# A change to a kernel

A Trainium2 kernel in raw Bass. Each change is traced through the code before it is run; then its result is given, and at the end why.

## The inputs

From the reference program:

~~~python
D_MODEL = 1024
BATCH = 1
SEQ = 256
DEPTH = 2
DEC_BATCH = 8
DEC_SEQ = 4
PAST_LEN = 2048
PAGE_SIZE = 128
N_BRANCH = 4
BRANCH_WIDTH = D_MODEL // N_BRANCH
EPS = 1e-6
GLA_HEADS = 4
GLA_HEAD_K = BRANCH_WIDTH // GLA_HEADS // 2
GLA_HEAD_V = BRANCH_WIDTH // GLA_HEADS
GLA_GATE_RANK = 16
GLA_GATE_TAU = 16.0
GLA_CHUNK = 32
MLA_HEADS = 4
MLA_NOPE_DIM = 64
MLA_ROPE_DIM = 32
MLA_V_DIM = BRANCH_WIDTH // MLA_HEADS
MLA_Q_LORA = 256
MLA_KV_LORA = 128
ROPE_THETA = 10000.0
Q_BLOCK = 128
RWKV_HEADS = 4
RWKV_HEAD = BRANCH_WIDTH // RWKV_HEADS
RWKV_DECAY_LORA = 64
RWKV_A_LORA = 64
RWKV_GATE_LORA = 128
RWKV_LN_EPS = 64e-5
MLSTM_HEADS = 4
MLSTM_HEAD_QK = BRANCH_WIDTH // MLSTM_HEADS
MLSTM_HEAD_V = BRANCH_WIDTH // MLSTM_HEADS
MLSTM_CHUNK = 64
MEM_LEN = 256
CA_HEADS = 4
CA_HEAD_DIM = D_MODEL // CA_HEADS
D_FF = 2816
CONV_W = 3
GLA_SIZES = (GLA_HEADS * GLA_HEAD_K, GLA_HEADS * GLA_HEAD_K, GLA_HEADS * GLA_HEAD_V, GLA_GATE_RANK, GLA_HEADS * GLA_HEAD_V)
~~~

The reference program's inputs, by name, type and shape:

~~~text
x_prompt: float32 [1, 256, 1024]
x_sample: float32 [8, 4, 1024]
mem_prompt: float32 [1, 256, 1024]
cache_ckv: float32 [2, 160, 128, 128]
cache_kpe: float32 [2, 160, 128, 32]
page_table: int32 [8, 16]
cache_mem_k: float32 [2, 8, 256, 4, 256]
cache_mem_v: float32 [2, 8, 256, 4, 256]
state_gla: float32 [2, 8, 4, 32, 64]
state_rwkv: float32 [2, 8, 4, 64, 64]
state_rwkv_shift: float32 [2, 8, 1024]
state_mlstm_c: float32 [2, 8, 4, 64, 64]
state_mlstm_n: float32 [2, 8, 4, 64]
state_mlstm_m: float32 [2, 8, 4]
state_conv: float32 [2, 8, 2, 2816]
norm_pre_mix: float32 [2, 1024]
norm_post_mix: float32 [2, 1024]
norm_pre_ca: float32 [2, 1024]
norm_post_ca: float32 [2, 1024]
norm_pre_ffn: float32 [2, 1024]
norm_post_ffn: float32 [2, 1024]
w_in: float32 [2, 1024, 7352]
gla_w_gate2: float32 [2, 16, 128]
gla_b_gate: float32 [2, 128]
gla_norm: float32 [2, 64]
mla_norm_q: float32 [2, 256]
mla_norm_kv: float32 [2, 128]
mla_w_uq: float32 [2, 256, 384]
mla_w_uk: float32 [2, 4, 128, 64]
mla_w_uv: float32 [2, 4, 128, 64]
rwkv_mu: float32 [2, 1024]
rwkv_w0: float32 [2, 256]
rwkv_w2: float32 [2, 64, 256]
rwkv_a0: float32 [2, 256]
rwkv_a2: float32 [2, 64, 256]
rwkv_g2: float32 [2, 128, 256]
rwkv_k_k: float32 [2, 256]
rwkv_k_a: float32 [2, 256]
rwkv_r_k: float32 [2, 4, 64]
rwkv_ln_w: float32 [2, 256]
rwkv_ln_b: float32 [2, 256]
mlstm_i_bias: float32 [2, 4]
mlstm_f_bias: float32 [2, 4]
mlstm_norm: float32 [2, 256]
w_branch: float32 [2, 4, 256, 1024]
w_out: float32 [2, 1024, 1024]
ca_norm_mem: float32 [2, 1024]
ca_w_q: float32 [2, 1024, 1024]
ca_w_k: float32 [2, 1024, 1024]
ca_w_v: float32 [2, 1024, 1024]
ca_w_o: float32 [2, 1024, 1024]
ffn_w_up: float32 [2, 1024, 5632]
ffn_conv_w: float32 [2, 3, 2816]
ffn_conv_b: float32 [2, 2816]
ffn_w_down: float32 [2, 2816, 1024]
~~~

## The kernel

This version passes the check below. Parts that the changes do not touch are left out, as marked.

~~~python
from contextlib import ExitStack
import numpy as np
import concourse.bass as bass
from concourse import mybir
F32 = mybir.dt.float32
I32 = mybir.dt.int32
ALU = mybir.AluOpType
ACT = mybir.ActivationFunctionType
AX = mybir.AxisListType
P = 128
D = 1024
KD = D // P
L = 2
TP, NB, TS = 256, 8, 4
# ... lines 15 to 76 left out
    tiles, at = [], 0
# ... lines 78 to 163 left out
for _n, _names in (
# ... lines 165 to 168 left out
        (4, "ca_max_s ca_p_s ca_pn_s ca_pt_s ca_pts ml_b ml_e ml_s ml_w mla_max_s mla_maxt mla_nm mla_ols mla_os mla_ot mla_p_s mla_pt_s "
# ... lines 170 to 187 left out
EACH.update({f"kv_full_pool{b}": 16 * POOL_PAGES[b] for b in range(NB)})
def program(nc, t_in, t_out):
    with ExitStack() as ctx:
# ... lines 191 to 199 left out
        def at(name, n=1):
            return S(name), n + PLACE.get(name, 0) + now[0] * EACH[SERIES.get(name, name)]
        def before(name, n=1):
# ... lines 203 to 220 left out
        ps = ctx.enter_context(nc.psum_tensor("banks", [P, 8, 512], F32))
# ... lines 222 to 435 left out
            def __init__(self, eng, chain):
                self.eng, self.chain, self.n = eng, chain, {}
            def __call__(self, ins, signal=None):
                name = SERIES.get(signal or self.chain, signal or self.chain)
                self.n[name] = self.n.get(name, 0) + 1
                own = self.n[name] - now[0] * EACH.get(name, 0)
                assert signal not in PLACE or 0 < own - PLACE[signal] <= TIMES[name], signal
                assert name == self.chain or 0 < own <= EACH[name], (name, own)
                ins.then_inc(S(name), 1)
                self.eng.wait_ge(S(name), self.n[name])
        dq = {}
        def dma(eng, name, dst, src):
            dq[name] = dq.get(name, 0) + 16
            eng.dma_start(dst, src).then_inc(S(name), 16)
        def dram(layer, name, group=t_in):
            return group[name][layer]
        def page_numbers(eng, b, parts):
            return [(p, eng.value_load(pages[0:1, b * PAGES + p:b * PAGES + p + 1], min_val=0, max_val=POOL - 1))
                    for p in range(PAGES) if p % 4 in parts]
        def cache(eng, layer, b, numbers, full="kv_full"):
            for p, page in numbers:
                src = t_in["pool"][layer, bass.ds(page, 1)].rearrange("g p a -> (g p) a")
                eng.dma_start(kv[b][p % 4][:, p // 4, :], src).then_inc(S(f"{full}{b}"), 16)
        with nc.Block() as block:
            @block.sync
            def _(sp):
                for k in range(KD):
                    sp.dma_start(X[:, k, :], t_in["x"][:, k, :]).then_inc(S(f"load_x{k}"), 16)
                sp.dma_start(pages[:, :], t_in["pages"]).then_inc(S("load_pages"), 16)
                for layer in range(L):
                    now[0] = layer
                    def slot(s):
                        if s >= RING:
                            sp.wait_ge(*at("gemm_done", slot_done(s - RING)))
                        elif layer:
                            sp.wait_ge(*before("gemm_done", slot_done(next(r for r in range(NSLOT - RING, NSLOT) if r % RING == s))))
                        sp.dma_start(ring[:, s % RING, :], t_in["w"][layer, s, :, :]).then_inc(S(f"slot_full{s % RING}"), 16)
                    for s in range(N_IN):
                        if s or layer:
                            slot(s)
                        if s == RING - 1:
                            if layer == 0:
                                sp.dma_start(con[:, NCON1:], t_in["const"][:, NCON1:]).then_inc(S("load_con"), 16)
                                sp.wait_ge(S("load_pages"), 16)
                            else:
                                sp.wait_ge(*before("gemm_done", len(TILES)))
                                sp.wait_ge(*before("stores_conv", 16))
                                sp.wait_ge(*before("post_ffn_done", KD))
                        for b, parts in {4: [(0, (0, 1, 2, 3))], 7: [(1, (0, 1, 2, 3))], 10: [(2, (3,))]}.get(s, []):
                            cache(sp, layer, b, page_numbers(sp, b, parts))
                    second, third = page_numbers(sp, 2, (0, 1, 2)), page_numbers(sp, 3, (3,))
                    sp.wait_ge(*at("gemm_done", slot_done(N_IN - 4)))
# ... lines 488 to 494 stand in the diff
                    cache(sp, layer, 5, half[1])
                    for s in range(N_IN, NSLOT):
                        if s in slot_after:
# ... lines 498 to 508 stand in the diff
                sp.wait_ge(S("store_y"), 16 * KD)
            @block.gpsimd
            def _(pool):
                dma(pool, "load_shift", r_hs[:, :, :], dram(0, "shift"))
                added = 0
                for layer in range(L):
                    now[0] = layer
                    def fold(norm):
                        nonlocal added
                        pool.wait_ge(*at(norm + "_sq", 1))
                        for k in range(1, KD):
                            pool.wait_ge(*at(norm + "_sq", k + 1))
                            ins = nc.gpsimd.tensor_tensor(SQ[:, 0, :], SQ[:, 0, :], SQ[:, k, :], ALU.add)
                            if k < KD - 1:
                                added += 1
                                ins.then_inc(S("square_added"), 1)
                                pool.wait_ge(S("square_added"), added)
                        ins.then_inc(S("rows_folded"), 1)
                    fold("pre_mix")
                    if layer == 0:
                        dma(pool, "load_mat", mat[:, :], dram(0, "mat"))
                        dma(pool, "load_gla", g_s0[:, :, :], dram(0, "gla"))
                        dma(pool, "load_m0", l_m0[0:4, :], dram(0, "ml_m"))
                    pool.wait_ge(*at("gla_state"))
                    if layer + 1 < L:
                        dma(pool, "load_shift", r_hs[:, :, :], dram(layer + 1, "shift"))
                    dma(pool, "stores", dram(layer, "gla_p", t_out), g_st[:, NCH, :])
                    dma(pool, "stores", dram(layer, "gla_s", t_out), g_s1[:, :, :])
                    pool.wait_ge(*at("mla_norm"))
                    dma(pool, "stores", dram(layer, "ckv", t_out), m_ck[:, :])
                    dma(pool, "stores", dram(layer, "kpe", t_out), m_kp[0:32, :])
                    if layer == 0:
# ... lines 541 to 558 stand in the diff
                    dma(pool, "load_ml", l_n0[:, :, :], dram(layer, "ml_n"))
                    pool.wait_ge(*at("ml_state"))
                    dma(pool, "stores_ml", dram(layer, "ml_c_s", t_out), l_c0[:, :, :])
                    dma(pool, "stores_ml", dram(layer, "ml_n_s", t_out), l_n0[:, :, :])
                    dma(pool, "stores_ml", dram(layer, "ml_c_p", t_out), l_cp[:, :, :])
                    dma(pool, "stores_ml", dram(layer, "ml_n_p", t_out), l_np[:, :])
                    dma(pool, "stores_ml", dram(layer, "ml_m_ps", t_out), l_mo[0:4, :])
                    pool.wait_ge(*at("stores_ml", 80))
                    pool.wait_ge(*at("ml_done"))
                    dma(pool, "load_rw", r_s0[:, :, :], dram(layer, "rwkv"))
                    pool.wait_ge(*at("rw_state"))
                    if layer + 1 < L:
                        dma(pool, "load_mat", mat[:, :], dram(layer + 1, "mat"))
                    dma(pool, "stores_rw", dram(layer, "rwkv_s", t_out), r_s0[:, :, :])
                    dma(pool, "stores_rw", dram(layer, "rwkv_p", t_out), r_st[:, :, :])
                    dma(pool, "stores_rw", dram(layer, "shift_ps", t_out), r_sh[:, :, :])
                    pool.wait_ge(*at("rw_done"))
                    pool.wait_ge(*at("stores_rw", 48))
                    dma(pool, "load_mem", c_mem[:, :, :], t_in["mem"])
                    for i in range(2 * NB):
                        if i == 6:
                            fold("pre_ca")
                            read_done(pool, "mem_v1")
                        elif i >= MEM_SLOTS:
                            j = i - MEM_SLOTS
                            pool.wait_ge(*at("ca_ss_s", j + 1) if j < NB else at("ca_o_s", j - NB + 1))
                        src = t_in["mem_k" if i < NB else "mem_v"][layer, i % NB]
                        dma(pool, f"ca_full{i % MEM_SLOTS}", c_kv[i % MEM_SLOTS][:, :], src)
                        if i == 6:
                            dma(pool, "stores_mem", dram(layer, "mem_kt", t_out), c_mkt[:, :, :])
                            dma(pool, "stores_mem", dram(layer, "mem_v", t_out), c_mv[:, :, :])
                    pool.wait_ge(*at("ca_oc_s"))
                    pool.wait_ge(*at("stores_mem", 32))
                    dma(pool, "load_conv", f_s[:, :, :], dram(layer, "conv"))
                    fold("pre_ffn")
                    if layer + 1 < L:
                        dma(pool, "load_gla", g_s0[:, :, :], dram(layer + 1, "gla"))
                        dma(pool, "load_m0", l_m0[0:4, :], dram(layer + 1, "ml_m"))
                    pool.wait_ge(*at("conv_state", KF))
                    dma(pool, "stores_conv", dram(layer, "conv_ps", t_out), f_o[:, :, :])
                    pool.wait_ge(*at("stores_conv", 16))
            @block.tensor
            def _(pe):
                for layer in range(L):
                    now[0] = layer
                    mm = nc.tensor.matmul
                    def add(out, lhs, rhs):
                        return mm(out, lhs, rhs, start=False, stop=True, skip_group_check=True)
                    def put(out, lhs, rhs):
                        return mm(out, lhs, rhs, start=True, stop=True, skip_group_check=True)
                    def turn(out, in_):
                        k = in_.shape[0]
                        return nc.tensor.transpose(out, in_, ident[0:k, 0:k])
# ... lines 612 to 658 left out
                    def mix(until):
                        for g, t, k in mixture[mixed[0]:until]:
                            d, n = t[1]
                            if k == 0:
                                bank_free(g)
                                if t[0] == "up" and d == 0 and n >= 2:
                                    pe.wait_ge(*at("ml_done" if n == 3 else "rw_done"))
                            slot_here(t[2] + k)
                            last = mm(ps[:, BANK[g], 0:N], block_of(t[2] + k), H[:, k, :] if t[0] == "gate" else O[:, 2 * n + k, :],
                                      start=k == 0, stop=k == t[3] - 1)
                            if k == t[3] - 1:
                                last.then_inc(S("gemm_done"), 1)
                        mixed[0] = until
# ... lines 672 to 799 left out
                            two = [(h, slice(32 * h, 32 * h + 32), ps[:, 2 * qt + h // 2, 256 * odd:256 * odd + nk])
                                   for h in (odd, 2 + odd)]
                            for h, r, out in two:
                                put(out, m_ql[:, h, q], m_ck[:, 0:nk])
                            for h, r, out in two:
                                last = add(out, m_qp[r, q], m_kp[r, 0:nk])
                        last.then_inc(S("mla_s"), 1)
                    fill(16)
                    for qt in range(2):
                        pe.wait_ge(*at("mla_pn", qt + 1))
                        for b in range(qt + 1):
                            for h in range(4):
                                last = turn(ps[:, 4 + b, h * P:(h + 1) * P], m_p[qt][:, h, b * P:(b + 1) * P])
                        last.then_inc(S("mla_pt"), 1)
                        fill(8)
                        pe.wait_ge(*at("mla_ptc", qt + 1))
                        for h in range(4):
                            for b in range(qt + 1):
                                last = mm(ps[:, qt, h * P:(h + 1) * P], m_cktok[:, b, :], m_pt[:, b, h, :],
                                          start=b == 0, stop=b == qt)
                        last.then_inc(S("mla_ol"), 1)
                        fill(4)
                    pe.wait_ge(*at("mla_qs"))
                    put(ps[:, 2, 0:P], ident, C("bias_own", P))
                    for b in range(NB):
                        g, f = b // 2, b % 2
                        add(ps[0:NS, 2, NS * g:NS * g + NS], m_qz[:, g, 32 * f:32 * f + 32], m_ck[:, TP:N])
                    for b in range(NB):
                        g, f = b // 2, b % 2
                        last = add(ps[0:NS, 2, NS * g:NS * g + NS], m_qpz[0:32, g, P * f:P * f + 32], m_kp[0:32, TP:N])
                    last.then_inc(S("mla_own"), 1)
                    def scores(b):
                        g, f = b // 2, b % 2
                        bank = S_BANK[g]
                        if b == 4:
                            pe.wait_ge(*at("mla_olc", 2))
                        pe.wait_ge(*at(f"kv_full{b}", 16 * (PAGES - POOL_PAGES[b])))
                        if POOL_PAGES[b]:
                            pe.wait_ge(*at(f"kv_full_pool{b}", 16 * POOL_PAGES[b]))
                        out = [ps[32 * j:32 * j + 32, bank, :].rearrange("p (i k) -> p i k", i=4) for j in range(4)]
                        for j in range(4):
                            mm(out[j], m_qz[:, g, 32 * f:32 * f + 32], turned(b, j), start=f == 0, stop=True, skip_group_check=True)
                        for k in range(0, P, 32):
                            for j in range(4):
                                last = add(out[j][:, :, k:k + 32], m_qpz[:, g, P * f + k:P * f + k + 32], rotary(b, j))
                        last.then_inc(S("page_scores"), 1)
                    def maxima(g):
                        if g == 1:
                            pe.wait_ge(*at("mla_olc", 2))
                        pe.wait_ge(*at("mla_top", g + 1))
                        turn(ps[0:1, TOP_BANK[g], 0:P], m_top[:, g:g + 1]).then_inc(S("mla_topt"), 1)
                    def maxima_back(g):
                        pe.wait_ge(*at("mla_max_s", g + 1))
                        turn(ps[:, TOP_BANK[g], P:P + 1], m_row).then_inc(S("mla_maxt"), 1)
                    def shares(g):
                        pe.wait_ge(*at("mla_p_s", g + 1))
                        for i in range(4):
                            turn(ps[:, 3, i * P:(i + 1) * P], m_ps[:, i * P:(i + 1) * P])
                        turn(ps[0:NS, 2, 2 * P:3 * P], m_po).then_inc(S("mla_pt_s"), 1)
                    def values(g):
                        pe.wait_ge(*at("mla_pts", g + 1))
                        put(ps[:, 2, 384:385], C("sum_own", P), m_sums[:, 0:1])
                        add(ps[:, 2, 384:385], C("sum_own", P), m_sums[:, 1:2])
                        for b in (2 * g, 2 * g + 1):
                            c = P + P * (b % 2)
                            for i in range(4):
                                for j in range(4):
                                    r = slice(32 * j, 32 * j + 32)
                                    mm(ps[r, 2, c:c + P], m_pts[:, i, r], latents(b, j)[:, i, :],
                                       start=i == 0 and b % 2 == 0, stop=True, skip_group_check=True)
                            last = add(ps[0:NS, 2, c:c + P], m_pot[:, 0:NS], m_cktok[0:NS, 2, :])
                            last.then_inc(S("mla_pv"), 1)
                    def outputs(g):
                        pe.wait_ge(*at("mla_os", g + 1))
                        for f in range(2):
                            last = put(ps[:, 2, 16 * f:16 * f + 16], m_os[:, P * f:P * f + P], m_selr[:, 16 * f:16 * f + 16])
                        last.then_inc(S("mla_ot"), 1)
                    scores(0)
                    scores(1)
                    fill(4)
                    maxima(0)
                    scores(2)
                    maxima_back(0)
                    scores(3)
                    shares(0)
                    fill(4)
                    maxima(1)
                    values(0)
                    maxima_back(1)
                    fill(4)
                    outputs(0)
                    fill(2)
                    shares(1)
                    fill(4)
                    values(1)
                    fill(4)
                    outputs(1)
                    fill(6)
                    scores(4)
                    fill(4)
                    scores(5)
                    mix(3)
                    maxima(2)
                    mix(5)
                    maxima_back(2)
                    mix(6)
# ... lines 906 to 928 stand in the diff
                    for i, (c0, n) in enumerate(TT):
                        turn(ps[0:n, 0, i * 8:i * 8 + 4], l_g[0:4, c0:c0 + n])
                        turn(ps[0:n, 0, i * 8 + 4:i * 8 + 8], l_rows[0:4, L_WE + c0:L_WE + c0 + n])
                    for hp in range(2):
                        sel = C("sel_p", 2 * P, 4)[:, hp * P:(hp + 1) * P]
                        put(ps[:, 1 + hp, 0:N], sel, l_rows[0:4, L_EM:L_EM + N])
                        put(ps[:, 3, hp * NS:(hp + 1) * NS], sel, l_rows[0:4, L_WI:L_WI + NS])
                        put(ps[:, 3, 64 + hp * NB:64 + (hp + 1) * NB], sel, l_rows[0:4, L_SO:L_SO + NB])
                    for i, (c0, n) in enumerate(TT):
                        for hp in range(2):
                            c = i % 2 * 256 + hp * P
                            last = turn(ps[0:n, 4 + i // 2, c:c + P], PR[:, MK + hp, c0:c0 + n])
                    last.then_inc(S("ml_turned"), 1)
                    mix(20)
                    pe.wait_ge(*at("ml_k"))
                    for hp in range(2):
                        if hp:
                            pe.wait_ge(*at("ml_em"))
                        for h in (2 * hp, 2 * hp + 1):
                            bias = ps[:, (4, 5, 1, 2)[h], :]
                            sel = C("sel_h", 4 * P, 4)[:, h * P:(h + 1) * P]
                            put(bias[:, 0:128], ident, C("bias_m", 416)[:, 0:128])
                            add(bias[:, 256:416], ident, C("bias_m", 416)[:, 256:416])
                            add(bias[:, 0:256], sel, l_nm[0:4, 0:TP])
                            add(bias[:, 256:416], sel, l_nm[0:4, P:N]).then_inc(S("ml_b"), 1)
                        if hp:
                            mix(24)
                            pe.wait_ge(*at("ml_w", 2))
                        pair = [(ps[:, 3 * odd, :], PR[64 * odd:64 * odd + 64, MK + hp, :], PR[64 * odd:64 * odd + 64, MQ + hp, :])
                                for odd in range(2)]
                        for qk, k, q in pair:
                            put(qk[:, 0:256], k[:, 0:P], q[:, 0:TP])
                        for qk, k, q in pair:
                            put(qk[:, 256:384], k[:, P:TP], q[:, P:TP])
                        for qk, k, q in pair:
                            put(qk[0:NS, 384:416], k[:, TP:N], q[:, TP:N]).then_inc(S("ml_s"), 1)
                        mix(22 + 4 * hp)
                    pe.wait_ge(*at("ml_w", 4))
                    halves = [(h, slice(64 * (h % 2), 64 * (h % 2) + 64), h // 2) for h in range(4)]
                    def lhs(den, h, i, n):
                        return C("ones", 64, n) if den else VT[0:n, i, 256 + h * 64:256 + (h + 1) * 64]
                    sums = [(den, h, r, hp, ps[r, 3 * hp if den else 4 + hp, :]) for den in range(2) for h, r, hp in halves]
                    for den, h, r, hp, out in sums:
                        put(out[:, 0:P], lhs(den, h, 0, P), l_w[:, h, 0:P])
                    mix(26)
                    for den, h, r, hp, out in sums:
                        put(out[:, P:TP], lhs(den, h, 0, P), l_w[:, h, P:TP])
                    mix(28)
                    for den, h, r, hp, out in sums:
                        add(out[:, P:TP], lhs(den, h, 1, P), l_w[:, h, 256:384])
                    mix(30)
                    for den, h, r, hp, out in sums:
                        put(out[:, TP:N], lhs(den, h, 2, NS), l_w[0:NS, h, 384:416])
# ... lines 982 to 1207 left out
                    def mem_values(half, tok):
                        gemm(tiles_of(f"mem_v{half}")[tok][0], None, lhs=lambda k: c_mem[:, k, tok * P:(tok + 1) * P])
# ... lines 1210 to 1292 left out
            def _(act):
# ... lines 1294 to 1297 left out
                for layer in range(L):
# ... lines 1299 to 1340 left out
                    rms("pre_mix")
                    tables(SILU)
                    for g, t in tiles_of("in")[EARLY:]:
                        tile_ready(g)
                        j, src = t[1], ps[:, BANK[g], :]
                        if True:
                            step(A(PR[:, j, :], src[:, 0:N], ACT.Silu if j in (GR, GR + 1) else ACT.Copy), "bank_read_act")
                        if j == GR + 1:
                            tables(LOG_EXP)
                    late = iter(tiles_of("late"))
                    def late_out():
                        g, t = next(late)
                        tile_ready(g)
                        j, src = t[1], ps[:, BANK[g], :]
                        if j >= RW:
                            if j == RW:
                                wait("halo")
                            step(A(ext_prompt(RE[:, j - RW, :]), src[:, 0:TP], ACT.Copy))
                            copy(ext_sample(RE[:, j - RW, :]), per_batch(src[:, TP:N], TS), "bank_read_act")
                        else:
                            copy(PR[:, j, :], src[:, 0:N], "bank_read_act")
                    wait("gla_abs")
                    step(A(g_t3, g_t2, ACT.Exp))
                    step(A(g_t3, g_t3, ACT.Ln, bias=one), "gla_log")
                    for g, t in tiles_of("in_tok"):
                        if t[1] == 1:
                            wait("gla_cum")
                            step(A(g_eb, g_cum, ACT.Exp, scale=1.0 / 16))
                            step(A(g_enb, g_cum, ACT.Exp, scale=-1.0 / 16))
                            step(A(g_ebe, g_t2, ACT.Exp, scale=1.0 / 16), "gla_exp")
                        tile_ready(g)
                        if t[1] < 2:
                            copy(VT[:, t[1], :], ps[:, BANK[g], :], "bank_read_act")
                        else:
                            for j in range(4):
                                copy(VT[0:NS, 2, j * P:(j + 1) * P], ps[NS * j:NS * j + NS, BANK[g], 0:P],
                                     "bank_read_act" if j == 3 else None)
                    wait("bank_read_dve", EARLY)
                    step(A(m_sq, PR[:, CQ:CQ + 3, :], ACT.Square), "mla_sq")
                    late_out()
                    wait("gla_o")
                    step(A(SQ[:, 0:2, :], ps[:, 0:2, 0:N], ACT.Square), "gla_sq")
                    wait("gla_ss")
                    step(A(g_ra, ps[:, 2:4, 0:N], ACT.Ln, bias=eps, scale=1.0 / 64))
                    step(A(g_ra, g_ra, ACT.Exp, scale=-0.5), "gla_r")
                    wait("mla_ss")
                    step(A(m_rr[:, 0, :], ps[:, 4, 0:N], ACT.Ln, bias=eps, scale=1.0 / 256))
                    step(A(m_rr[:, 1, :], ps[:, 5, 0:N], ACT.Ln, bias=eps, scale=1.0 / 128))
                    step(A(m_rr, m_rr, ACT.Exp, scale=-0.5), "mla_r")
                    for i in range(3):
                        late_out()
                    wait("ml_abs")
                    step(A(l_t[0:4, :], l_t[0:4, :], ACT.Exp))
# ... lines 1394 to 1399 stand in the diff
                        for h in range(4):
# ... lines 1401 to 1407 stand in the diff
                        for b in range(qt + 1):
                            copy(m_pt[:, b, :, :], ps[:, 4 + b, :].rearrange("p (h t) -> p h t", h=4),
                                 "mla_ptc" if b == qt else None)
                        wait("mla_ol", qt + 1)
                        copy(m_ol[:, :, qt * P:(qt + 1) * P], ps[:, qt, :].rearrange("p (h t) -> p h t", h=4), "mla_olc")
                        late_out()
                    def exps(g):
                        wait("mla_nm", g + 1)
                        step(A(m_ps, ps[:, S_BANK[g], :], ACT.Exp, bias=m_top[:, g:g + 1], scale=SCALE_MLA, accum_out=m_sums[:, 0:1]))
                        step(A(m_po, m_own[:, NS * g:NS * g + NS], ACT.Exp, bias=m_top[:, g:g + 1], scale=SCALE_MLA,
                               accum_out=m_sums[:, 1:2]), "mla_p_s")
                    late_out()
                    wait("ml_rows")
                    step(A(l_rows[0:4, :], l_rows[0:4, :], ACT.Exp), "ml_exp")
                    exps(0)
                    late_out()
                    exps(1)
                    for i in range(3):
                        late_out()
                    exps(2)
                    exps(3)
                    wait("mla_o")
                    copy(O[:, 2:4, :], ps[:, 0:2, 0:N], "mla_done")
                    gates = enumerate(tiles_of("gate"))
                    def gates_made(*raw):
                        for gate in raw:
                            step(A(gate, gate, ACT.Sigmoid), "gate_made")
                    def gate_out(later=False):
                        k, (g, t) = next(gates)
                        if k >= 4:
                            wait("ml_ds")
                        if k >= 9:
                            wait("bank_read_dve", READ_NO[tiles_of("up")[k - 5][0]])
                        tile_ready(g)
                        step(A(gate_place(k), ps[:, BANK[g], 0:N], ACT.Copy if later else ACT.Sigmoid), "bank_read_act")
                        return gate_place(k)
                    raw_gates = [gate_out(later=True), gate_out(later=True)]
                    wait("ml_gw")
                    for h in range(4):
                        wait("ml_b", h + 1)
                        for a, b, i, n in ((0, 256, 0, P), (256, 384, 1, P), (384, 416, 2, NS)):
                            step(A(l_w[0:n, h, a:b], ps[0:n, (4, 5, 1, 2)[h], a:b], ACT.Exp, bias=l_gw[0:n, i * 8 + h:i * 8 + h + 1]),
                                 "ml_e" if i == 2 else None)
                    tables(SIGMOID)
                    gates_made(*raw_gates)
                    wait("rw_pm")
                    step(A(r_tw[0:64, :], SQ[0:64, 6, :], ACT.Tanh))
                    step(A(r_sg, SQ[:, 7, :], ACT.Sigmoid), "rw_tw")
                    step(A(PR[:, MO:MO + 2, :], PR[:, MO:MO + 2, :], ACT.Sigmoid))
                    gate_out()
                    gate_out()
                    tables(LOG_EXP)
                    raw_gates = [gate_out(later=True)]
# ... lines 1461 to 1562 left out
                    def mem_values(half, tok):
                        g, t = tiles_of(f"mem_v{half}")[tok]
                        tile_ready(g)
                        copy(c_mv[:, tok, half * 512:(half + 1) * 512], ps[:, BANK[g], :], "bank_read_act")
# ... lines 1567 to 1625 left out
            def _(dve):
                step = Steps(dve, "dve_step")
                for layer in range(L):
# ... lines 1629 to 1771 left out
                    step(v.tensor_tensor_scan(l_me[0:4, :], l_fe[0:4, :], l_ie[0:4, :], 0.0, ADD, MAX))
                    step(v.tensor_tensor_scan(l_b[0:4, :], C("reset_m", N, 4), l_x[0:4, :], 0.0, MUL, ADD))
                    tt(l_nm[0:4, 0:TP], l_b[0:4, 0:TP], ext_prompt(l_me[0:4]), SUB)
                    tt(smp(l_nm[0:4]), smp(l_b[0:4]), ext_sample(l_me[0:4]), SUB)
                    tt(l_g[0:4, 0:TP], ext_prompt(l_ie[0:4]), l_b[0:4, 0:TP], SUB)
                    tt(smp(l_g[0:4]), ext_sample(l_ie[0:4]), smp(l_b[0:4]), SUB)
                    rows = l_rows[0:4]
                    tt(rows[:, L_EM:L_EM + N], l_nm[0:4, :], l_b[0:4, :], SUB)
                    m0 = l_m0[0:4, :].rearrange("p (b o) -> p b o", o=1)
                    tt(per_batch(rows[:, L_WI:L_WI + NS], TS), smp(l_nm[0:4]), bc(m0, [4, NB, TS]), ADD)
                    ts(rows[:, L_WE:L_WE + TP], l_g[0:4, 0:TP], l_nm[0:4, TP - 1:TP], None, ADD)
                    nm_end = smp(l_nm[0:4])[:, :, TS - 1:TS]
                    tt(per_batch(rows[:, L_WE + TP:L_WE + N], TS), smp(l_g[0:4]), bc(nm_end, [4, NB, TS]), ADD)
                    copy(l_mo[0:4, 0:1], l_me[0:4, TP:TP + 1])
                    copy(l_mo[0:4, 1:1 + NB].rearrange("p (b o) -> p b o", o=1), ext_sample(l_me[0:4])[:, :, TS - 1:TS])
                    tt(rows[:, L_SO:L_SO + NB].rearrange("p (b o) -> p b o", o=1), m0, nm_end, ADD, "ml_rows")
                    wait("mla_own")
                    copy(m_own, ps[:, 2, 0:P])
                    step(v.tensor_reduce(m_otop, ps[:, 2, 0:P].rearrange("p (g k) -> p g k", k=NS), AX.X, MAX), "mla_own_max")
                    def page_tops(g):
                        wait("page_scores", 2 * g + 2)
                        step(v.tensor_reduce(m_top[:, g:g + 1], ps[:, S_BANK[g], :], AX.X, MAX))
                        tt(m_top[:, g:g + 1], m_top[:, g:g + 1], m_otop[:, g:g + 1], MAX, "mla_top")
                    def query_tops(g):
                        wait("mla_topt", g + 1)
                        step(v.tensor_reduce(m_tops, ps[0:1, TOP_BANK[g], 0:P].rearrange("p (k q) -> p q k", k=4), AX.X, MAX))
                        copy(m_row.rearrange("p (k q) -> p k q", k=4),
                             m_tops.rearrange("p (o q) -> p o q", o=1).broadcast_to([1, 4, 32]), "mla_max_s")
                    def tops_back(g):
                        wait("mla_maxt", g + 1)
                        ts(m_top[:, g:g + 1], ps[:, TOP_BANK[g], P:P + 1], -SCALE_MLA, None, MUL, signal="mla_nm")
                    def shares_turned(g):
                        wait("mla_pt_s", g + 1)
                        if g:
                            wait("mla_pv", 2 * g)
                        copy(m_pot, ps[0:NS, 2, 2 * P:3 * P])
                        copy(m_pts, ps[:, 3, :].rearrange("p (i r) -> p i r", i=4), "mla_pts")
                    def latent_sums(g):
                        wait("mla_pv", 2 * g + 2)
                        step(v.reciprocal(m_recs, ps[:, 2, 384:385]))
                        ts(m_selr, C("sel_own", 32), m_recs, None, MUL)
                        copy(m_os, ps[:, 2, P:3 * P], "mla_os")
                    def query_outputs(g):
                        wait("mla_ot", g + 1)
                        j = TP + 2 * TS * g
                        copy(m_ol[:, :, j:j + 2 * TS].rearrange("p h (f t) -> p h f t", f=2),
                             ps[:, 2, 0:32].rearrange("p (f h t) -> p h f t", f=2, h=4), "mla_ols")
                    for g in (0, 2):
                        page_tops(g)
                        query_tops(g)
                        tops_back(g)
                        shares_turned(g)
# ... lines 1824 to 1831 stand in the diff
                    wait("mla_done")
                    wait("ml_turned")
                    copy(l_gw[:, 0:16], ps[:, 0, 0:16])
                    copy(l_gw[0:NS, 16:24], ps[0:NS, 0, 16:24], "ml_gw")
                    for i, (c0, n) in enumerate(TT):
                        c = i % 2 * 256
                        for h0, nh, r0 in ((0, 4, 0),) if i < 2 else ((0, 4, 0), (2, 2, 64)):
                            tt(l_kw[r0:r0 + n, i, h0 * 64:(h0 + nh) * 64].rearrange("p (h k) -> p h k", h=nh),
                               ps[0:n, 4 + i // 2, c + h0 * 64:c + (h0 + nh) * 64].rearrange("p (h k) -> p h k", h=nh),
                               l_gw[0:n, i * 8 + 4 + h0:i * 8 + 4 + h0 + nh].rearrange("p (h o) -> p h o", o=1)
                               .broadcast_to([n, nh, 64]), MUL)
                    stt(l_qw, ps[:, 3, 0:2 * NS].rearrange("p (a b) -> p a b", a=2), 0.125, PR[:, MQ:MQ + 2, TP:N], MUL, MUL)
                    copy(l_so, ps[:, 3, 64:64 + 2 * NB].rearrange("p (a b) -> p a b", a=2), "ml_k")
                    copy(l_h, ps[:, 1:3, 0:N], "ml_em")
                    wait("load_ml", 32)
                    def spread(out, r0, src, signal=None):
                        tt(out[r0:r0 + NS].rearrange("p h (b v) -> p h b v", b=NB),
                           src.rearrange("p (h o v) -> p h o v", h=2, o=1).broadcast_to([NS, 2, NB, 64]),
                           C("batch", NB, NS).rearrange("p (o b u) -> p o b u", o=1, u=1)
                           .broadcast_to([NS, 2, NB, 64]), MUL, signal)
                    for hp in range(2):
                        spread(l_vb, 64 * hp, VT[0:NS, 2, 256 + hp * P:256 + (hp + 1) * P])
                    tt(l_nq.rearrange("p a (b t) -> p a b t", b=NB), l_qw.rearrange("p a (b t) -> p a b t", b=NB),
                       l_n0.rearrange("p a (b o) -> p a b o", o=1).broadcast_to([P, 2, NB, TS]), MUL)
                    ups = enumerate(tiles_of("up"))
                    def up_out():
                        k, (g, t) = next(ups)
                        d, n = t[1]
                        wait("gemm_done", g + 1)
                        if k in MADE_LATER:
                            wait("gate_made", MADE_LATER.index(k) + 1)
                        else:
                            wait("bank_read_act", gate_read(d, n))
                        tt(RS if n else mixed_rows[:, d, :], ps[:, BANK[g], 0:N], gate_place(k), MUL, "bank_read_dve")
                        if n:
                            tt(mixed_rows[:, d, :], mixed_rows[:, d, :], RS, ADD, "mixed" if n == 2 else None)
                        if k == MEM_SCALED_AT:
                            normed("mem", c_mem, c_rs)
                    tt(r_d, RE[:, :, 0:EXT - 1], RE[:, :, 1:EXT], SUB)
                    copy(r_sh[:, :, 0:1], RE[:, :, TP:TP + 1])
                    copy(r_sh[:, :, 1:1 + NB], RE[:, :, 1 + TP:EXT].rearrange("p a (b t) -> p a b t", t=1 + TS)[:, :, :, TS])
                    for h in range(4):
                        wait("ml_e", h + 1)
                        if h % 2 == 0:
                            wait("ml_s", h + 2)
                        qk = ps[:, 3 * (h % 2), :]
                        stt(l_w[:, h, 0:384], qk[:, 0:384], 0.125, l_w[:, h, 0:384], MUL, MUL)
                        stt(l_w[0:NS, h, 384:416], qk[0:NS, 384:416], 0.125, l_w[0:NS, h, 384:416], MUL, MUL, "ml_w")
                        for j in (2 * h, 2 * h + 1):
                            stt(SQ[:, j, 0:TP], r_d[:, j, 0:TP], V("mu", j), ext_prompt(RE[:, j, :]), MUL, ADD)
                            stt(smp(SQ[:, j, :]), per_batch(r_d[:, j, TP:EXT - 1], 1 + TS)[:, :, 1:1 + TS], V("mu", j),
                                ext_sample(RE[:, j, :]), MUL, ADD, "rw_pm" if j == 7 else None)
                    for i in range(3):
# ... lines 1885 to 2117 left out
def constants():
# ... lines 2119 to 2143 left out
    part, half, tok = row // 32, row // 16 % 2, row % TS
    group, key = np.arange(P)[None, :] // NS, np.arange(P)[None, :] % NS
    put("bias_own", np.where((part == 0) & (key // TS == 2 * group + half) & (key % TS <= tok), 0.0, NEG))
# ... lines 2147 to 2151 left out
        at = CON["sel_p"] + h // 2 * P + h % 2 * 64
        c[h, at:at + 64] = 1
    put("batch", (np.arange(NS)[:, None] // TS == np.arange(NB)[None, :]) * 1.0)
    half = 16
    freq = (np.float32(10000.0) ** (-np.arange(half, dtype=np.float32) / np.float32(half))).astype(np.float32)
# ... lines 2157 to 2287 left out
~~~

## The check

Each version is built for the chip and then run in the instruction-level simulator with its race detector on. The run must end, and the outputs must be finite and agree with the reference within bounds. A version can fail by a data race, a semaphore race, a deadlock, NaN or inf, wrong values, a read of memory that it has not written, or a refusal by the build. The simulator fills memory that was never written with NaN and refuses most reads of bytes that still belong to an earlier tile.

## Change 1, to the kernel above

~~~diff
--- before.py
+++ after.py
@@ -488,7 +488,7 @@
                     cache(sp, layer, 2, second)
                     sp.wait_ge(*at("gemm_done", slot_done(N_IN - 3)))
                     cache(sp, layer, 3, third)
-                    half = page_numbers(sp, 4, (0, 1)), page_numbers(sp, 5, (0, 1))
+                    half = [page_numbers(sp, b, (0, 1)) for b in range(4, NB)]
                     sp.wait_ge(*at("mla_pv", 1))
                     cache(sp, layer, 4, half[0])
                     sp.wait_ge(*at("mla_pv", 2))
@@ -498,11 +498,10 @@
                             sp.wait_ge(*at("mla_pv", slot_after[s] + 1))
                         slot(s)
                         if s == N_IN:
-                            half = page_numbers(sp, 6, (0, 1)), page_numbers(sp, 7, (0, 1))
                             sp.wait_ge(*at("mla_pv", 4))
-                            cache(sp, layer, 6, half[0])
+                            cache(sp, layer, 6, half[2])
                             sp.wait_ge(*at("gemm_done", slot_done(N_IN - 1)))
-                            cache(sp, layer, 7, half[1])
+                            cache(sp, layer, 7, half[3])
                 for k in range(KD):
                     sp.wait_ge(*at("post_ffn_done", k + 1))
                     sp.dma_start(t_out["y"][:, k, :], X[:, k, :]).then_inc(S("store_y"), 16)
@@ -541,18 +540,17 @@
                         pool.wait_ge(S("load_pages"), 16)
                     cache(pool, layer, 3, page_numbers(pool, 3, (0,)), "kv_full_pool")
                     third = page_numbers(pool, 3, (1, 2))
+                    half = [page_numbers(pool, b, (2, 3)) for b in range(4, NB)]
                     pool.wait_ge(*at("mla_ol", 2))
                     cache(pool, layer, 3, third, "kv_full_pool")
-                    half = page_numbers(pool, 4, (2, 3)), page_numbers(pool, 5, (2, 3))
                     pool.wait_ge(*at("mla_pv", 1))
                     cache(pool, layer, 4, half[0], "kv_full_pool")
                     pool.wait_ge(*at("mla_pv", 2))
                     cache(pool, layer, 5, half[1], "kv_full_pool")
-                    half = page_numbers(pool, 6, (2, 3)), page_numbers(pool, 7, (2, 3))
                     pool.wait_ge(*at("mla_pv", 4))
-                    cache(pool, layer, 6, half[0], "kv_full_pool")
+                    cache(pool, layer, 6, half[2], "kv_full_pool")
                     pool.wait_ge(*at("gemm_done", slot_done(N_IN - 1)))
-                    cache(pool, layer, 7, half[1], "kv_full_pool")
+                    cache(pool, layer, 7, half[3], "kv_full_pool")
                     pool.wait_ge(*at("mla_done"))
                     pool.wait_ge(*at("stores", 64))
                     dma(pool, "load_ml", l_c0[:, :, :], dram(layer, "ml_c"))
@@ -906,23 +904,24 @@
                     scores(6)
                     shares(2)
                     scores(7)
+                    mix(8)
                     maxima(3)
                     values(2)
                     maxima_back(3)
-                    mix(8)
+                    mix(9)
                     outputs(2)
-                    mix(10)
+                    mix(12)
                     shares(3)
-                    mix(12)
+                    mix(14)
                     values(3)
-                    mix(14)
+                    mix(15)
                     outputs(3)
-                    mix(16)
                     pe.wait_ge(*at("mla_ols", NB // 2))
                     for h in range(4):
                         hb = 64 * (h % 2)
                         last = put(ps[hb:hb + 64, h // 2, 0:N], M("uv", h * 64, (h + 1) * 64), m_ol[:, h, :])
                     last.then_inc(S("mla_o"), 1)
+                    mix(16)
                     pe.wait_ge(*at("ml_exp"))
                     read_done(pe, "late")
                     pe.wait_ge(*at("mla_done"))
@@ -1394,6 +1393,7 @@
                     step(A(l_t[0:4, :], l_t[0:4, :], ACT.Ln, bias=one[0:4, :]), "ml_log")
                     wait("mla_ql")
                     copy(m_ql, ps[:, 0:4, 0:N], "mla_qlc")
+                    late_out()
                     for qt in range(2):
                         nk = (qt + 1) * P
                         wait("mla_max", qt + 1)
@@ -1401,7 +1401,7 @@
                             c = h % 2 * 256
                             step(A(m_p[qt][:, h, 0:nk], ps[:, 2 * qt + h // 2, c:c + nk], ACT.Exp, bias=m_nm[qt][:, h:h + 1],
                                    scale=SCALE_MLA, accum_out=m_sum[qt][:, h:h + 1]), "mla_p" if h == 3 else None)
-                    for i in range(3):
+                    for i in range(2):
                         late_out()
                     for qt in range(2):
                         wait("mla_pt", qt + 1)
@@ -1824,8 +1824,8 @@
                         page_tops(g + 1)
                         query_tops(g + 1)
                         latent_sums(g)
+                        tops_back(g + 1)
                         query_outputs(g)
-                        tops_back(g + 1)
                         shares_turned(g + 1)
                         latent_sums(g + 1)
                         query_outputs(g + 1)
~~~

### Trace

1. The hunks, in order.
- Hunk 1 (SP): `half` becomes four `page_numbers(sp, b, (0, 1))` lists for b = 4..7, loaded before `mla_pv` 1. It touches `pages` and SP registers.
- Hunk 2 (SP): the later loads for b = 6, 7 go; `cache` takes `half[2]` and `half[3]`.
- Hunk 3 (Pool): four lists for parts (2, 3), b = 4..7, are loaded before the wait on `mla_ol` 2, beside `third`.
- Hunk 4 (PE): the `mix` points become 8, 9, 12, 14, 15, and `mix(16)` moves behind `mla_o`. It touches `gemm_done`, banks `BANK[g]`, `slot_here` and `bank_free`.
- Hunk 5 (ACT): one `late_out()` moves from after the `mla_p` exps to before them, 3 → 2. It touches `gemm_done`, `bank_read_act`, `PR` and `RE`.
- Hunk 6 (DVE): `tops_back(g + 1)` and `query_outputs(g)` swap. It touches `mla_maxt`, `mla_nm`, `mla_ot`, `mla_ols` and bank 2.

2. How many values each list holds. PAST_LEN / PAGE_SIZE = 2048 / 128 = 16. The view `"p (i k) -> p i k", i=4` over four `j` parts agrees with 16 pages. The definition of `PAGES` is left out. `page_numbers` makes one `eng.value_load` for each `p` with `p % 4 in parts`, so four per part.

3. Live values on SP. Each value is used in `bass.ds(page, 1)` inside `cache`, so it lives from its load until its DMA is issued.
- Before: b = 0 held 16 at once. `second, third` held 12 + 4 = 16. The pairs (4, 5) and (6, 7) held 8 + 8 = 16. The peak was 16.
- After: `third` is consumed by `cache(sp, layer, 3, third)` on the line above. Then 4 × 8 = 32 values are loaded, and 16 of them stay live across `slot(N_IN)` until the caches for b = 6 and 7. The peak doubles to 32.

4. Live values on Pool.
- Before: `third` held 8, consumed before `half` with 16. The peak was 16.
- After: `third` (8) is still pending when `half` (32) is loaded, because `cache(pool, layer, 3, third, ...)` comes after the `mla_ol` wait. That gives 8 + 32 = 40 live values, besides what each `dma_start` needs to form its dynamic address.

Can one engine hold 40 such values? The Trainium skill does not say how many registers a sequencer offers. The passing code splits its loads so that no engine exceeds 16, even where this places loads later. This growth of 2.5 times is the only resource jump in the diff, and no printed line closes it.

5. Ordering of the earlier loads. `pages` is written once, by the DMA on `load_pages`. SP waits `S("load_pages"), 16` at `s == RING - 1` in layer 0, long before. Pool waits under `if layer == 0:` two lines above the new list. Nothing printed rewrites `pages`. The mapping is `half[0..3]` → b = 4, 5, 6, 7, as `cache` uses it. The waits before each `cache` (`mla_pv` 1, 2, 4 and `gemm_done`) are unchanged, and so are the `kv_full` counts. The data side holds.

6. DVE swap, g = 0.
- PE order: `values(0)`, `maxima_back(1)` (`mla_maxt` → 2), `outputs(0)` (waits `mla_os` 1, `mla_ot` → 1).
- DVE order now: `query_tops(1)`, `latent_sums(0)` (`mla_os` → 1), `tops_back(1)` (waits `mla_maxt` 2), `query_outputs(0)` (waits `mla_ot` 1).

`maxima_back(1)` needs only `mla_max_s` 2, which `query_tops(1)` raises earlier. No cycle forms, and g = 2 runs the same way with `maxima_back(3)` and `mla_maxt` 4.

7. What did the old order guard? `shares(1)` writes `ps[0:NS, 2, 2 * P:3 * P]` after `mla_p_s` 2, which follows `mla_nm` 2 from `tops_back(1)`.
- Before: `query_outputs(0)` read `ps[:, 2, 0:32]` ahead of `mla_nm` 2, so it was ordered before `shares(1)`.
- After: the read of bank 2, columns 0:32, can overlap the PE write to bank 2, columns 256:384, on partitions 0:32.

The bytes are disjoint, but the Trainium skill, "PSUM — Partial Sum Buffer", says two engines on one bank and quadrant collide whatever the address. Nothing printed orders this pair now. For it to occur in time, two ACT exps must finish before one short DVE copy, though the detector may judge by ordering alone. `latent_sums(0)` still precedes `tops_back(1)`, so its read of columns `P:3 * P` stays ordered before `shares(1)`. The transposes into bank 3 follow `shares_turned(0)` by the same chain.

8. A second pair from the swap. `tops_back(1)` reads `ps[:, TOP_BANK[1], P:P + 1]` after `mla_os` 1 is raised, so it can run beside `outputs(0)`, which writes bank 2. This matters only if `TOP_BANK[1]` or `TOP_BANK[3]` is 2. `TOP_BANK` is left out. `values(1)` waits `mla_pts` 2, raised after `query_outputs(0)`, so that side is covered.

9. The PE `mix` points. The sequence 6, 8, 9, 12, 14, 15, 16, 20 rises, so each entry is issued once.
- `mix(8)` now precedes `maxima(3)` and `values(2)`. `mix` can wait in `slot_here` and `bank_free`.
- SP holds slots at `slot_after` until some `mla_pv` value. If entries 6 or 7 need a slot gated on `mla_pv` 5 or 6, PE would wait for its own `values(2)`.
- Likewise `mix(14)` precedes `values(3)` (`mla_pv` 7, 8), where the old code stopped at 12.
- `bank_free` for a gate tile waits on ACT. ACT reaches `gate_out` only after `wait("mla_o")`. The old code ran through entry 16 before `mla_o`, so banks for those entries do not depend on it.

`slot_after` and `mixture` are left out, so the slot question cannot be settled from the printed lines.

10. The moved `late_out()`. The total is unchanged, and `bank_read_act` counts keep their order. The fifth late tile is now awaited before `mla_p`. PE must finish it without needing `mla_p`. The `fill` calls before the scores are left out. `fill(16)` follows `mla_s` and precedes `wait mla_pn`, so a tile finished there would still be reached without `mla_p`. If the tile is `j == RW`, ACT waits on `halo` first, and the producer of `halo` is not printed. The copy writes `PR[:, j]` or `RE` earlier by one block of exps, with no printed reader in between.

11. Weighing. The register demand of steps 3 and 4 arises at build time, on every schedule and before any simulation: 32 live values on SP and 40 on Pool, against a former peak of 16. The limit is not stated, so this is likely and not proven. Next comes the unordered bank 2 pair of step 7, a possible PSUM conflict. The slot and `halo` cycles of steps 9 and 10 are last, as they rest on unprinted lines. The forecast is a refusal by the build for lack of registers, most likely on the Pool engine.

Verdict before the run: the build refuses it (chance of passing: 35 in 100).

### Result

The version failed with a data race.

~~~text
PsumBankConflict: PSUM bank conflict (core 0): DVE READ(banks) and the earlier PE WRITE(banks) both use PSUM bank 2, partitions 0-31, and nothing orders them: the earlier instruction is PE instruction #509 and engine DVE is only synchronized with PE instructions through #502.
Prior Instruction I-5141 :  PE Matmult out=[dt.float32@banks_set+1280:[[4096, 32], [1, 128]]] in=[dt.float32@constants_set+132:[[4244, 128], [1, 128]], dt.float32@squares_set+1152:[[2304, 128], [1, 32]]] start_tensor_calc=True stop_tensor_calc=True is_transpose=True tile_size=(128, 32) tile_position=(0, 0)  update:S[mla_pt_s]++1
Current Instruction I-13724 : DVE TensorCopy wait:S[mla_ot]>=1 out=[dt.float32@work_set+16992:[[18208, 128], [288, 4], [1, 8]]] in=[dt.float32@banks_set+1024:[[4096, 128], [4, 4], [16, 2], [1, 4]]]  update:S[mla_ols]++1
~~~

## Trying a fix

Step 7 found this pair: PE #509 is `shares(1)` at 1280 (bank 2, column 256), while the DVE copy at 1024 is `query_outputs(0)`, `mla_ot` 1. PE must wait on `mla_ols`; this keeps the swap and also covers `shares(3)`.

~~~diff
--- before.py
+++ after.py
@@ -854,4 +854,6 @@
                         for i in range(4):
                             turn(ps[:, 3, i * P:(i + 1) * P], m_ps[:, i * P:(i + 1) * P])
+                        if g:
+                            pe.wait_ge(*at("mla_ols", g))
                         turn(ps[0:NS, 2, 2 * P:3 * P], m_po).then_inc(S("mla_pt_s"), 1)
                     def values(g):
~~~

The bank 2 transpose of `shares(g)` now follows `query_outputs(g - 1)`. No cycle forms: `outputs(g - 1)` precedes `shares(g)` on PE, and the copy needs only `mla_ot` g. The `mla_ols` count stays four per layer. The remaining risk is a second fault from the moved `mix` points, whose banks and slots rest on left-out lines and which the first failure may have hidden. A pass is likely. Chance of passing: 83 in 100.

The patched version passed the check.

The patched version passed; it was not run on a chip. The patch cures the fault: the bank 2 transposes of `shares(1)` and `shares(3)` now follow the copies, while the bank 3 transposes, issued ahead of the wait, stay free of it. The PE work queued behind the wait, such as `fill(4)` after `shares(1)`, is held as well. At g = 2 the wait adds no order, since `mla_nm` 3 already follows `query_outputs(1)` on DVE. The copy needs more than `mla_ot` g: at g = 1 and 3 it also stands behind `tops_back(g)` on DVE, which waits for `mla_maxt` g + 1. `maxima_back(g)` raises that ahead of `outputs(g - 1)` on PE, so there is still no cycle. The swap stays whole. The run tested no hunk alone.

## Why change 1 failed

The rule that decides the case is in the Trainium skill, "PSUM — Partial Sum Buffer": two engines must not use one bank and quadrant at once, even at disjoint columns. Before the change the DVE program order, carried on through `exps(1)`, kept the copy ahead of the transpose. By that page, an overlap on a chip raises `PSUM_COLLISION` and can corrupt the read; whether the two overlap there is not run.

The trace in hindsight. Step 7 named the exact pair, and step 11 ranked it second as "a possible PSUM conflict".

Step 4 inferred a register limit from "The passing code splits its loads so that no engine exceeds 16". Step 11 let that guess outrank a printed, unordered pair. The counts of 32 and 40 are right, but the failing version built, and the patched version keeps those loads. It also keeps the lines behind the doubts of steps 8 to 10.

Step 7 discounted its finding with "two ACT exps must finish before one short DVE copy". That understates the window: the copy first waits for `mla_ot` 1, so the exps can run during that wait, and only `fill(2)` and four transposes separate `outputs(0)` from the bank 2 write. The order is missing whatever the timing.

In step 9, `mix(16)` ends at entry 15, not 16. In step 5, Pool's wait on `load_pages` stands three lines above the new list, not two; the ordering it gives holds.

To carry over. When two steps on one engine are swapped, list the semaphore that now fires earlier and check each PSUM bank and quadrant it releases to another engine against the access that moved behind it. An unordered pair shown by printed lines ranks above a resource limit that is only guessed.
